# A change to a kernel

A Trainium2 kernel in Tile. Each change is traced through the code before it is run; then its result is given, and at the end why.

## The inputs

From the reference program:

~~~python
D_MODEL = 1024
BATCH = 1
SEQ = 512
DEPTH = 1
RET_HEADS = 8
RET_DK = 64
RET_DV = 128
DN_HEADS = 8
DN_DK = 128
DN_DV = 128
CHUNK = 128
SHORT_CONV = 4
FFN_CONV = 3
D_FF = 2816
ROPE_BASE = 10000.0
EPS = 1e-6
GN_EPS = 1e-5
RET_QK = RET_HEADS * RET_DK
RET_V = RET_HEADS * RET_DV
DN_QK = DN_HEADS * DN_DK
DN_V = DN_HEADS * DN_DV
SPLITS = (RET_QK, RET_QK, RET_V, RET_V, DN_QK, DN_QK, DN_V, DN_V, DN_HEADS, DN_HEADS, D_MODEL, D_MODEL)
D_IN = sum(SPLITS)
DN_CONV_CH = 2 * DN_QK + DN_V
kernel_name = "retention_gated_deltanet_convffn_hybrid"
_drawn_inputs = setup_inputs
def setup_inputs(seed: int = 0) -> dict:
    key = jax.random.key(seed)
    ks = jax.random.split(key, 20)
    f32 = jnp.float32
    nrm = lambda k, shape, s: jax.random.normal(k, shape, f32) * s
    dt = jnp.exp(jax.random.uniform(ks[6], (DEPTH, DN_HEADS), f32, np.log(1e-3), np.log(1e-1)))
    return {
        "x": jax.random.normal(ks[0], (BATCH, SEQ, D_MODEL), f32),
        "g_mix": 1.0 + nrm(ks[1], (DEPTH, D_MODEL), 0.05),
        "w_in": nrm(ks[2], (DEPTH, D_MODEL, D_IN), D_MODEL ** -0.5),
        "ret_norm_g": 1.0 + nrm(ks[3], (DEPTH, RET_V), 0.05),
        "dn_conv_w": nrm(ks[4], (DEPTH, SHORT_CONV, DN_CONV_CH), SHORT_CONV ** -0.5),
        "dn_a_log": jnp.log(jax.random.uniform(ks[5], (DEPTH, DN_HEADS), f32, 1.0, 16.0)),
        "dn_dt_bias": dt + jnp.log(-jnp.expm1(-dt)),
        "dn_norm_g": 1.0 + nrm(ks[7], (DEPTH, DN_DV), 0.05),
        "w_ret_br": nrm(ks[8], (DEPTH, RET_V, D_MODEL), RET_V ** -0.5),
        "w_dn_br": nrm(ks[9], (DEPTH, DN_V, D_MODEL), DN_V ** -0.5),
        "w_o": nrm(ks[10], (DEPTH, D_MODEL, D_MODEL), D_MODEL ** -0.5),
        "g_ffn": 1.0 + nrm(ks[11], (DEPTH, D_MODEL), 0.05),
        "w_up": nrm(ks[12], (DEPTH, D_MODEL, 2 * D_FF), D_MODEL ** -0.5),
        "ffn_conv_w": nrm(ks[13], (DEPTH, FFN_CONV, 2 * D_FF), FFN_CONV ** -0.5),
        "ffn_conv_b": nrm(ks[14], (DEPTH, 2 * D_FF), 0.01),
        "w_down": nrm(ks[15], (DEPTH, D_FF, D_MODEL), D_FF ** -0.5),
        "g_final": 1.0 + nrm(ks[16], (D_MODEL,), 0.05),
    }
def setup_inputs(seed=0):
    import zlib
    import numpy as np
    out = dict(_drawn_inputs(seed))
    spreads = {}
    factors = {'ret_norm_g': 3.634, 'dn_norm_g': 3.374, 'ffn_conv_b': 8.0}
    for name, (base, spread) in spreads.items():
        noise = np.random.default_rng([zlib.crc32(name.encode()), seed]).standard_normal(out[name].shape)
        drawn = base * np.exp(spread * noise) if base else spread * noise
        out[name] = __import__('jax').numpy.asarray(drawn.astype(out[name].dtype))
    for name, factor in factors.items():
        out[name] = (out[name] * factor).astype(out[name].dtype)
    return out
~~~

## The kernel

This version passes the check below.

~~~python
import heapq
from contextlib import ExitStack
import numpy as np
import concourse.bacc as bacc
import concourse.bass as bass
import concourse.tile as tile
from concourse import bass_utils, mybir
F32 = mybir.dt.float32
F32R = mybir.dt.float32r
AF = mybir.ActivationFunctionType
ALU = mybir.AluOpType
PSUM = bass.MemoryType.PSUM
DRAM = bass.MemoryType.DRAM
P = 128
T = 512
D = 1024
NT = T // P
KT = D // P
H = 8
RDK = 64
DFF = 2816
NF = DFF // P
EPS = 1e-6
GN_EPS = 1e-5
DK_SCALE = 128 ** -0.5
RQ, RK, RV, RG, DQ, DK_, DV_, DZ, DB, GR, GD = (
    0, 512, 1024, 2048, 3072, 4096, 5120, 6144, 7168, 7184, 8208)
P_CW, P_RG, P_DG, P_FW, P_FB, P_BA, P_GM, P_GF, P_N = 0, 96, 104, 105, 237, 281, 409, 417, 425
C_ID, C_U, C_QD, C_VD, C_GC, C_RC, C_RS, C_N = 0, 128, 256, 768, 776, 780, 1036, 1292
def weight_blocks():
    b = []
    for h in range(H):
        b += [("c", "w_in", o + h * P) for o in (DK_, DQ, DV_)]
    for o in (RQ, RK, RV, RV + 512):
        b += [("r", "w_in", 2 * i, o) for i in range(4)]
    b += [("c", "w_in", DZ + c * P) for c in range(8)]
    b += [("c", "w_in", RG + c * P) for c in range(8)]
    for c in range(8):
        b += [("c", "w_in", GD + c * P), ("c", "w_in", GR + c * P),
              ("c", "w_dn_br", c * P), ("c", "w_ret_br", c * P)]
    for o in (0, 512):
        b += [("r", "w_o", 2 * i, o) for i in range(4)]
    for j in range(NF):
        b += [("c", "w_up", j * P), ("c", "w_up", DFF + j * P)]
    for o in (0, 512):
        b += [("r", "w_down", 2 * i, o) for i in range(NF // 2)]
    return b
BLOCKS = weight_blocks()
class Order:
    HOP = 0.2
    def __init__(self):
        self.clock = 0.0
        self.free = {}
        self.tasks = []
        self.n = 0
        self.now = None
        self.done = None
    def issue(self, engine, us):
        at = self.clock if self.now is None else self.now
        self.done = self.free[engine] = max(self.free.get(engine, 0.0), at) + us
    def product(self, us):
        self.clock += us
        self.done = self.clock
    def spawn(self, gen, after=0.0):
        self.n += 1
        heapq.heappush(self.tasks, ((self.clock if self.now is None else self.now) + after, self.n, gen))
    def poll(self):
        while self.tasks and self.tasks[0][0] <= self.clock:
            at, _, gen = heapq.heappop(self.tasks)
            self.now, self.done = at, None
            try:
                more = next(gen) or 0.0
                at = (at if self.done is None else self.done + self.HOP) + more
                self.n += 1
                heapq.heappush(self.tasks, (at, self.n, gen))
            except StopIteration:
                pass
            self.now = None
    def hold(self, cond):
        while not cond():
            self.clock = max(self.clock, self.tasks[0][0])
            self.poll()
TABLES = (AF.Exp, AF.Silu, AF.Sigmoid)
class Engine:
    def __init__(self, order, name, engine, cost):
        self.order, self.name, self.engine, self.cost = order, name, engine, cost
        self.table = None
    def __getattr__(self, op):
        f = getattr(self.engine, op)
        def call(out, *args, **kw):
            n = 1
            for d in out.shape[1:]:
                n *= d
            us = self.cost(n) + (0.09 if "accum_out" in kw else 0.0)
            if len(args) > 1 and args[1] in TABLES and args[1] != self.table:
                self.table = args[1]
                us += 1.3
            self.order.issue(self.name, us)
            return f(out, *args, **kw)
        return call
class Products:
    def __init__(self, order, engine):
        self.order, self.engine = order, engine
    def matmul(self, out, lhsT, rhs, start, stop):
        m = max(lhsT.shape[-1], out.shape[-1])
        if lhsT.dtype == F32R:
            self.order.product(max(256, out.shape[-1]) / 2400)
        else:
            self.order.product(max(2 * m, 4 * out.shape[-1], 64) / 2400)
        self.engine.matmul(out, lhsT, rhs, start=start, stop=stop)
    def transpose(self, out, in_, identity):
        self.order.product(0.108)
        self.engine.transpose(out, in_, identity)
def body(nc, tc, ctx, io):
    sp = nc.sync
    order = Order()
    spawn, poll, hold = order.spawn, order.poll, order.hold
    vec = Engine(order, "vec", nc.vector, lambda n: 0.08 + 0.00104 * n)
    act = Engine(order, "act", nc.scalar, lambda n: 0.12 + 0.00085 * n)
    pool = Engine(order, "pool", nc.gpsimd, lambda n: 0.3 + 0.001 * n)
    pe = Products(order, nc.tensor)
    const = ctx.enter_context(tc.tile_pool(name="const", bufs=1))
    heap = ctx.enter_context(tc.tile_pool(name="heap", bufs=1))
    wp = ctx.enter_context(tc.tile_pool(name="wp", bufs=1))
    mini = ctx.enter_context(tc.tile_pool(name="mini", bufs=1))
    psp = ctx.enter_context(tc.tile_pool(name="psp", bufs=8, space=PSUM))
    dram = ctx.enter_context(tc.tile_pool(name="dram", bufs=1, space=DRAM))
    mix = ExitStack()
    small = mix.enter_context(tc.tile_pool(name="small", bufs=1))
    late = []
    HEAP, HEAP2, RAWB, WB = 62, 20, 3, 4
    def S(name, dt=F32):
        return heap.tile([P, T], dt, name=name, tag="s", bufs=HEAP)
    def S2(name, dt=F32):
        return late[0].tile([P, T], dt, name=name, tag="s2", bufs=HEAP2)
    def s4(name, n=4, bufs=16):
        return mini.tile([P, n], F32, name=name, tag=f"n{n}", bufs=bufs)
    def PS(name):
        return psp.tile([P, T], F32, name=name, tag="ps")
    def v3(ap, n=4):
        return ap.rearrange("p (n f) -> p n f", n=n)
    def bc(ap, f=P):
        return ap.unsqueeze(2).to_broadcast([ap.shape[0], ap.shape[1], f])
    def ck(n, f=P):
        return slice(n * f, (n + 1) * f)
    PW = 0.6
    raws, ready = {}, {}
    count = dict(fetch=0, split=0, take=0)
    def fetch():
        i = count["fetch"]
        if i < len(BLOCKS):
            raws[i] = wp.tile([P, D], F32, name="wraw", tag="wraw", bufs=RAWB)
            sp.dma_start(raws[i], io["w"][i])
            count["fetch"] += 1
    def weights():
        i = count["split"]
        if i == len(BLOCKS):
            return
        count["split"] += 1
        while i not in raws:
            yield 0.3
        raw = raws.pop(i)
        hi = wp.tile([P, D], F32R, name="whi", tag="whi", bufs=WB)
        act.copy(hi, raw)
        yield
        lo = wp.tile([P, D], F32R, name="wlo", tag="wlo", bufs=WB)
        vec.tensor_tensor(lo, raw, hi.bitcast(F32), ALU.subtract)
        ready[i] = (hi, lo)
        yield
        fetch()
    def take(kind):
        i = count["take"]
        count["take"] += 1
        assert BLOCKS[i][0] == kind
        hold(lambda: i in ready)
        hi, lo = ready.pop(i)
        n = 8 if kind == "c" else 2
        return v3(hi, n), v3(lo, n)
    def used():
        spawn(weights(), 0.1)
    def mm3(ps, whi, wlo, xhi, xlo, start, stop):
        pe.matmul(ps, whi, xhi, start=start, stop=False)
        pe.matmul(ps, whi, xlo, start=False, stop=False)
        pe.matmul(ps, wlo, xhi, start=False, stop=stop)
    def dense_c(x, name):
        whi, wlo = take("c")
        ps = PS(name)
        for k in range(KT):
            mm3(ps, whi[:, k], wlo[:, k], x[0][k], x[1][k], k == 0, k == KT - 1)
            poll()
        used()
        return ps
    def dense_c_halves(x, names, ready_half):
        ws = [take("c") for _ in names]
        pss = [PS(n) for n in names]
        for hf in range(2):
            c = ck(hf, 256)
            for w, ps in zip(ws, pss):
                for k in range(KT):
                    hold(lambda: ready_half(hf, k))
                    mm3(ps[:, c], w[0][:, k], w[1][:, k], x[0][k][:, c], x[1][k][:, c], k == 0, k == KT - 1)
                    poll()
                if hf:
                    used()
        return pss
    def dense_r(pss, x, k0=0, nb=4, last=KT, done=None, groups=(range(NT),)):
        blocks = {}
        for ts in groups:
            for i in range(nb):
                if i not in blocks:
                    blocks[i] = take("r")
                whi, wlo = blocks[i]
                hold(lambda: x[1][k0 + 2 * i + 1] is not None)
                for t in ts:
                    for kk in range(2):
                        k = k0 + 2 * i + kk
                        mm3(pss[t], x[0][k][:, ck(t)], x[1][k][:, ck(t)], whi[:, kk], wlo[:, kk],
                            k == 0, k == last - 1)
                        poll()
                    if done and i == nb - 1:
                        spawn(done(t))
                if ts is groups[-1]:
                    used()
    cst = const.tile([P, 256], F32, name="cst")
    cst2 = small.tile([P, C_N - 256], F32, name="cst2")
    prm = const.tile([P, P_N], F32, name="prm")
    ident = cst[:, C_ID:C_ID + P]
    umask = cst[:, C_U:C_U + P]
    ones = const.tile([P, P], F32, name="ones")
    vec.memset(ones, 1.0)
    mhalf = const.tile([P, 4], F32, name="mhalf")
    vec.memset(mhalf, -0.5)
    def rsqrt(out, ms):
        pool.tensor_tensor(out, ms, mhalf[:, :out.shape[1]], ALU.pow)
    def load_rows(src, n, S=S):
        g = [S(f"{n}{i}") for i in range(2)]
        for i in range(2):
            sp.dma_start(g[i], src[ck(i, T)].partition_broadcast(P))
        return g
    def row_scale(ssq, out):
        r = s4("rs", 1)
        vec.scalar_tensor_tensor(r, ssq[:, :1], EPS, ssq[:, 1:], ALU.add, ALU.add)
        yield
        rsqrt(out, r)
    def half_ssq(ssq, i, half, junk):
        if i == 0:
            act.activation(junk, half, AF.Square, scale=1.0 / 32.0, accum_out=ssq[:, i:i + 1])
        else:
            vec.scalar_tensor_tensor(junk, half, 1.0 / 1024.0, half, ALU.mult, ALU.mult, accum_out=ssq[:, i:i + 1])
    def split(dst_hi, dst_lo, src, scale=None):
        if scale is None:
            act.copy(dst_hi, src)
            yield
            vec.tensor_tensor(dst_lo, src, dst_hi.bitcast(F32), ALU.subtract)
        else:
            act.activation(dst_hi, src, AF.Identity, scale=scale)
            yield
            vec.scalar_tensor_tensor(dst_lo, src, scale, dst_hi.bitcast(F32), ALU.mult, ALU.subtract)
    def transpose4(src, name):
        pt = PS(name)
        for n in range(NT):
            pe.transpose(pt[:, ck(n)], src[:, ck(n)], ident)
        return pt
    xv = io["x"].rearrange("(t p) d -> t p d", p=P)
    x_in = [[S(f"x{t}{i}") for i in range(2)] for t in range(NT)]
    alog = const.tile([P, H], F32, name="alog")
    dtb = const.tile([P, H], F32, name="dtb")
    for t in range(NT):
        for i in range(2):
            sp.dma_start(x_in[t][i], xv[t, :, ck(i, T)])
        if t == 0:
            sp.dma_start(cst, io["cst"][:, :256])
        if t == 1:
            sp.dma_start(prm, io["prm"])
            fetch()
    for i in range(1, RAWB):
        fetch()
    sp.dma_start(alog, io["dn_a_log"].partition_broadcast(P))
    sp.dma_start(dtb, io["dn_dt_bias"].partition_broadcast(P))
    sp.dma_start(cst2, io["cst"][:, 256:])
    xs_all = [None] * NT
    def norm_in(t):
        xs = [S(f"xs{t}{i}") for i in range(2)]
        ssq = s4("ssqx", 2)
        for i in range(2):
            half_ssq(ssq, i, x_in[t][i], xs[i])
        yield
        rr = s4("rr", 1)
        yield from row_scale(ssq, rr)
        yield
        vec.tensor_scalar(xs[0], x_in[t][0], rr, None, ALU.mult)
        act.activation(xs[1], x_in[t][1], AF.Identity, scale=rr)
        xs_all[t] = xs
    for t in range(NT):
        spawn(norm_in(t), (3.4, 4.9, 8.0, 9.5)[t])
    ba_hi = const.tile([P, 8 * 16], F32R, name="ba_hi")
    ba_lo = const.tile([P, 8 * 16], F32R, name="ba_lo")
    spawn(split(ba_hi, ba_lo, prm[:, P_BA:P_BA + P]), 5.5)
    ba_hi, ba_lo = v3(ba_hi, 8), v3(ba_lo, 8)
    for i in range(WB):
        spawn(weights(), (7.6, 11.5, 13.0, 14.5)[i])
    uhi = [S(f"uhi{k}", F32R) for k in range(KT)]
    ulo = [S(f"ulo{k}", F32R) for k in range(KT)]
    u = (uhi, ulo)
    u_ready = set()
    def u_split(hf, k, pt):
        yield from split(uhi[k][:, ck(hf, 256)], ulo[k][:, ck(hf, 256)], pt, prm[:, P_GM + k:P_GM + k + 1])
        u_ready.add((hf, k))
    def u_half(hf):
        while not (xs_all[2 * hf] and xs_all[2 * hf + 1]):
            yield 0.1
        yield 0.6
        for k2 in range(KT // 2):
            pt = PS("pt")
            for kk in range(2):
                k = 2 * k2 + kk
                for t in range(2):
                    pe.transpose(pt[:, ck(2 * kk + t)], xs_all[2 * hf + t][k // 4][:, ck(k % 4)], ident)
            for kk in range(2):
                spawn(u_split(hf, 2 * k2 + kk, pt[:, ck(kk, 256)]))
            yield 0.3
    for hf in range(2):
        spawn(u_half(hf), 4.0 + 4.0 * hf)
    def t48(name):
        return const.tile([P, NT, H], F32, name=name)
    def hn(name):
        return const.tile([P, H, NT], F32, name=name)
    def flat(a):
        return a.rearrange("p h n -> p (h n)")
    beta, G, eG, egl, ekd = hn("beta"), hn("G"), hn("eG"), hn("egl"), hn("ekd")
    g_dram = dram.tile([32, P], F32, name="g_dram")
    e_dram = dram.tile([32, P], F32, name="e_dram")
    have = set()
    def decays(pba):
        ba_c = const.tile([16, T], F32, name="ba_c")
        act.copy(ba_c, pba[:16])
        yield
        pbt = PS("pbt")
        for t in range(NT):
            pe.transpose(pbt[:, ck(t, 16)], ba_c[:, ck(t)], ident[:16, :16])
        ba = const.tile([P, NT, 16], F32, name="ba")
        e = const.tile([P, NT, 16], F32, name="e")
        ea = const.tile([P, H], F32, name="ea")
        yield
        act.activation(ea, alog, AF.Exp)
        vec.tensor_copy(ba, pbt[:, :64].rearrange("p (t c) -> p t c", c=16))
        vec.tensor_tensor(ba[:, :, 8:], ba[:, :, 8:], dtb.unsqueeze(1).to_broadcast([P, NT, H]), ALU.add)
        vec.scalar_tensor_tensor(e, ba, -1.0, ba, ALU.mult, ALU.min)
        yield
        act.activation(e, e, AF.Exp)
        yield
        z, z2, pl = t48("z"), t48("z2"), t48("pl")
        ec = e[:, :, 8:]
        vec.tensor_scalar(z, ec, 2.0, None, ALU.add)
        vec.reciprocal(z, z)
        vec.tensor_tensor(z, z, ec, ALU.mult)
        vec.tensor_tensor(z2, z, z, ALU.mult)
        vec.tensor_scalar(pl, z2, 2.0 / 17.0, 2.0 / 15.0, ALU.mult, ALU.add)
        for m in (13, 11, 9, 7, 5, 3, 1):
            vec.tensor_tensor(pl, pl, z2, ALU.mult)
            vec.tensor_scalar(pl, pl, 2.0 / m, None, ALU.add)
        vec.tensor_tensor(pl, pl, z, ALU.mult)
        vec.scalar_tensor_tensor(pl, ba[:, :, 8:], 0.0, pl, ALU.max, ALU.add)
        gneg = hn("gneg")
        vec.scalar_tensor_tensor(gneg.rearrange("p h n -> p n h"), pl, -1.0,
                                 ea.unsqueeze(1).to_broadcast([P, NT, H]), ALU.mult, ALU.mult)
        num, den = t48("num"), t48("den")
        vec.scalar_tensor_tensor(num, ba[:, :, :8], 0.0, e[:, :, :8], ALU.is_ge, ALU.max)
        vec.tensor_scalar(den, e[:, :, :8], 1.0, None, ALU.add)
        vec.reciprocal(den, den)
        vec.tensor_tensor(beta.rearrange("p h n -> p n h"), num, den, ALU.mult)
        yield 1.0
        pg = PS("pg")
        pe.matmul(pg[:, :32], umask, flat(gneg), start=True, stop=True)
        pe.matmul(pg[:, 32:64], ones, flat(gneg), start=True, stop=True)
        yield
        gl = hn("gl")
        vec.tensor_copy(flat(G), pg[:, :32])
        vec.tensor_copy(flat(gl), pg[:, 32:64])
        vec.tensor_tensor(ekd, gl, G, ALU.subtract)
        yield
        act.activation(eG, G, AF.Exp)
        act.activation(egl, gl, AF.Exp)
        act.activation(ekd, ekd, AF.Exp)
        yield
        pgt = PS("pgt")
        pe.transpose(pgt[:32, :P], flat(G), ident)
        pe.transpose(pgt[:32, P:2 * P], flat(eG), ident)
        yield
        gt = const.tile([32, 2 * P], F32, name="gt")
        vec.tensor_copy(gt, pgt[:32, :2 * P])
        sp.dma_start(g_dram, gt[:, :P])
        sp.dma_start(e_dram, gt[:, P:])
        have.add("G")
    em, egb = {}, {}
    def row_of(d, h):
        return d[4 * h:4 * h + 4, :].rearrange("n f -> (n f)").partition_broadcast(P)
    def decay_tiles(hs):
        while "G" not in have:
            yield 0.3
        for h in hs:
            spawn(decay_tile(h))
            yield 0.7
    def decay_tile(h):
        gb = S(f"gb{h}")
        sp.dma_start(gb, row_of(g_dram, h))
        yield 5.0 if h < GH else 2.6
        for n in range(NT):
            vec.tensor_scalar(gb[:, ck(n)], gb[:, ck(n)], G[:, h, n:n + 1], None, ALU.subtract)
        vec.scalar_tensor_tensor(gb, gb, -1.0, gb, ALU.mult, ALU.min)
        yield
        act.activation(gb, gb, AF.Exp)
        em[h] = gb
    def conv_silu(ps, ci, name):
        w = prm[:, P_CW + 4 * ci:P_CW + 4 * ci + 4]
        acc = S(name)
        act.activation(acc, ps, AF.Identity, scale=w[:, 3:4])
        yield
        for j in (2, 1, 0):
            s = 3 - j
            vec.scalar_tensor_tensor(acc[:, s:], ps[:, :T - s], w[:, j:j + 1], acc[:, s:], ALU.mult, ALU.add)
        yield
        act.activation(acc, acc, AF.Silu)
        yield
        return acc
    GH = 4
    NS = GH * NT
    NP = 4 * NS
    tts = [small.tile([P, NT, P], F32, name=f"tt{i}") for i in range(GH)]
    tas = [small.tile([P, NT, 64], F32, name=f"ta{i}") for i in range(GH)]
    def clear():
        for tl in tts + tas:
            pool.memset(tl, 0.0)
            yield 3.0
    spawn(clear(), 30.0)
    a_dram = [dram.tile([4, GH, NT, 32, 32], F32, name=f"a_dram{g}") for g in range(2)]
    x_dram = [dram.tile([4, GH, NT, 32, 32], F32, name=f"x_dram{g}") for g in range(2)]
    R32 = [ck(b, 32) for b in range(4)]
    heads = [dict(h=h, got=set()) for h in range(H)]
    def k_front(hd, ps):
        h = hd["h"]
        kT = hd["kT"] = yield from conv_silu(ps, 8 + h, f"k{h}")
        yield PW
        pkk = PS("pkk")
        for n in range(NT):
            pe.matmul(pkk[:, ck(n)], kT[:, ck(n)], kT[:, ck(n)], start=True, stop=True)
        yield
        A = hd["A"] = S(f"A{h}")
        ssk = s4("ssk")
        for n in range(NT):
            vec.scalar_tensor_tensor(A[:, ck(n)], pkk[:, ck(n)], 1.0, ident, ALU.mult, ALU.mult,
                                     accum_out=ssk[:, n:n + 1])
        vec.tensor_scalar(ssk, ssk, EPS, None, ALU.add)
        rk = s4("rk")
        yield
        rsqrt(rk, ssk)
        yield
        while h not in em:
            yield 0.3
        c1, c2, s = (mini.tile([P, 4], F32, name=n, tag=n, bufs=10) for n in ("c1", "c2", "sr"))
        vec.tensor_tensor(c1, beta[:, h], rk, ALU.mult)
        vec.tensor_tensor(s, c1, rk, ALU.mult)
        vec.scalar_tensor_tensor(c2, s, -1.0, eG[:, h], ALU.mult, ALU.mult)
        for n in range(NT):
            vec.scalar_tensor_tensor(A[:, ck(n)], pkk[:, ck(n)], s[:, n:n + 1], em[h][:, ck(n)], ALU.mult, ALU.mult)
        yield
        pool.affine_select(v3(em[h]), v3(em[h]), [[0, NT], [1, P]], ALU.is_ge, 0.0, base=0, channel_multiplier=-1)
        hd["c1"], hd["c2"] = c1, c2
        yield
        for b in range(4):
            sp.dma_start(a_dram[h // GH][b, h % GH].rearrange("n i j -> i n j"), v3(A)[R32[b], :, R32[b]])
        hd["got"].add("k")
    def q_front(hd, ps):
        h = hd["h"]
        qT = hd["qT"] = yield from conv_silu(ps, h, f"q{h}")
        yield PW
        pqt = transpose4(qT, "pqt")
        yield
        ssq = s4("ssqq")
        junk = S("junk")
        for n in range(NT):
            act.activation(junk[:, ck(n)], pqt[:, ck(n)], AF.Square, accum_out=ssq[:, n:n + 1])
        yield
        vec.tensor_scalar(ssq, ssq, EPS, None, ALU.add)
        rq = s4("rq")
        yield
        rsqrt(rq, ssq)
        yield
        rqs = hd["rqs"] = mini.tile([P, 4], F32, name="rqs", tag="rqs", bufs=10)
        vec.tensor_scalar(rqs, rq, DK_SCALE, None, ALU.mult)
        while "k" not in hd["got"]:
            yield 0.3
        gb = S(f"egb{h}")
        sp.dma_start(gb, row_of(e_dram, h))
        pqk = PS("pqk")
        for n in range(NT):
            pe.matmul(pqk[:, ck(n)], hd["kT"][:, ck(n)], qT[:, ck(n)], start=True, stop=True)
        yield
        hd["attn"] = em.pop(h)
        vec.tensor_tensor(hd["attn"], pqk, hd["attn"], ALU.mult)
        yield 1.5
        vec.tensor_tensor(qT, qT, gb, ALU.mult)
        hd["got"].add("q")
    def v_front(hd, ps):
        vT = yield from conv_silu(ps, 16 + hd["h"], f"v{hd['h']}")
        while "k" not in hd["got"]:
            yield 0.3
        yield PW
        pvt = transpose4(vT, "pvt")
        yield
        hd["vtok"] = S(f"vtok{hd['h']}")
        vec.tensor_tensor(v3(hd["vtok"]), v3(pvt), bc(hd["c1"]), ALU.mult)
        hd["got"].add("v")
    def solve(g):
        group = heads[g * GH:(g + 1) * GH]
        while not all("k" in hd["got"] for hd in group):
            yield 0.3
        while g > 0 and not all("o" in hd["got"] for hd in heads[(g - 1) * GH:g * GH]):
            yield 0.3
        sa = [heap.tile([P, 32, 16], F32, name=f"sa{i}", tag="s", bufs=HEAP) for i in range(2)]
        adv = a_dram[g].rearrange("b h n i j -> (b h n) i j")
        for i in range(2):
            sp.dma_start(sa[i][:NP], adv[:, :, ck(i, 16)])
        xx = small.tile([P, 32, 32], F32, name="xx", tag="xx", bufs=1)
        tmp = small.tile([P, 32, 32], F32, name="xtmp", tag="xtmp", bufs=1)
        pool.memset(xx[:NP], 0.0)
        pool.memset(xx.rearrange("p a b -> p (a b)")[:NP, ::33], 1.0)
        yield 6.0
        for j in range(31):
            shp = [NP, j + 1, 31 - j]
            a = sa[j // 16][:NP, j + 1:, j % 16].unsqueeze(1).to_broadcast(shp)
            tv, xv_ = tmp[:NP, :j + 1, j + 1:], xx[:NP, :j + 1, j + 1:]
            vec.tensor_tensor(tv, a, xx[:NP, :j + 1, j:j + 1].to_broadcast(shp), ALU.mult)
            vec.tensor_tensor(xv_, xv_, tv, ALU.subtract)
            yield
        sp.dma_start(x_dram[g].rearrange("b h n i j -> (b h n) (i j)"), xx[:NP].rearrange("p a b -> p (a b)"))
        for i, hd in enumerate(group):
            for b in range(4):
                sp.dma_start(tts[i][R32[b], :, R32[b]], x_dram[g][b, i].rearrange("n j i -> j n i"))
        yield 6.5
        for i, hd in enumerate(group):
            spawn(solve_up(hd, i), i * 1.0)
    def solve_up(hd, i):
        tt, ta, A = tts[i], tas[i], v3(hd["A"])
        R = R32
        for b, c in ((0, 0), (1, 1), (2, 0)):
            vec.transpose(ta[R[b], :, ck(c, 32)], tt[R[b], :, R[b]])
        pm, pn = PS("pm0"), PS("pn0")
        for n in range(NT):
            c = ck(n, 32)
            pe.matmul(pm[:32, c], A[R[1], n, R[0]], tt[R[1], n, R[1]], start=True, stop=True)
            pe.matmul(pn[:32, c], A[R[3], n, R[2]], tt[R[3], n, R[3]], start=True, stop=True)
        yield
        m1 = S("m1")
        vec.tensor_scalar(m1[R[0], :128], pm[:32, :128], -1.0, None, ALU.mult)
        vec.tensor_scalar(m1[R[2], :128], pn[:32, :128], -1.0, None, ALU.mult)
        yield PW
        pm, pn = PS("pm1"), PS("pn1")
        for n in range(NT):
            c = ck(n, 32)
            pe.matmul(pm[:32, c], ta[R[0], n, :32], m1[R[0], c], start=True, stop=True)
            pe.matmul(pn[:32, c], ta[R[2], n, :32], m1[R[2], c], start=True, stop=True)
            pe.matmul(pm[:32, ck(8 + n, 32)], m1[R[0], c], ta[R[0], n, :32], start=True, stop=True)
        yield
        act.copy(tt[R[0], :, R[1]], v3(pm[:32, :128]))
        act.copy(tt[R[2], :, R[3]], v3(pn[:32, :128]))
        act.copy(ta[R[1], :, :32], v3(pm[:32, 256:384]))
        yield 0.3
        pm = PS("pm2")
        for n in range(NT):
            pe.matmul(pm[:64, ck(n, 64)], A[64:, n, :64], tt[64:, n, 64:], start=True, stop=True)
        pkt = transpose4(hd["kT"], "pkt")
        yield
        vec.tensor_scalar(m1[:64, 128:384], pm[:64, :256], -1.0, None, ALU.mult)
        hd["ktok"] = S(f"ktok{hd['h']}")
        vec.tensor_tensor(v3(hd["ktok"]), v3(pkt), bc(ekd[:, hd["h"]]), ALU.mult)
        yield 0.3
        pm = PS("pm3")
        for n in range(NT):
            pe.matmul(pm[:64, ck(n, 64)], ta[:64, n], m1[:64, 128 + n * 64:192 + n * 64], start=True, stop=True)
        yield
        act.copy(tt[:64, :, 64:], v3(pm[:64, :256]))
        while not {"q", "v"} <= hd["got"]:
            yield 0.3
        yield 0.3
        yield from scan(hd, i)
    doT = {}
    def scan(hd, i):
        h = hd["h"]
        o = S(f"o{h}")
        ssqo = s4("ssqo")
        st = None
        for n in range(NT):
            c = ck(n)
            ps = v3(PS("psc"))
            R = hd["vtok"][:, c]
            if n > 0:
                pe.matmul(ps[:, 0], hd["kT"][:, c], st, start=True, stop=True)
                yield
                R = small.tile([P, P], F32, name="R", tag="R", bufs=5)
                vec.scalar_tensor_tensor(R, ps[:, 0], hd["c2"][:, n:n + 1], hd["vtok"][:, c], ALU.mult, ALU.add)
                yield
            pe.matmul(ps[:, 1], tts[i][:, n], R, start=True, stop=True)
            yield
            vn = small.tile([P, P], F32, name="vn", tag="vn", bufs=5)
            act.copy(vn, ps[:, 1])
            yield
            if n < NT - 1:
                pe.matmul(ps[:, 3], hd["ktok"][:, c], vn, start=True, stop=True)
            if n > 0:
                pe.matmul(ps[:, 2], hd["qT"][:, c], st, start=True, stop=False)
            pe.matmul(ps[:, 2], hd["attn"][:, c], vn, start=(n == 0), stop=True)
            yield
            if n < NT - 1:
                sn = small.tile([P, P], F32, name="Sn", tag="Sn", bufs=8)
                if n == 0:
                    vec.tensor_copy(sn, ps[:, 3])
                else:
                    vec.scalar_tensor_tensor(sn, st, egl[:, h, n:n + 1], ps[:, 3], ALU.mult, ALU.add)
                st = sn
            act.activation(o[:, c], ps[:, 2], AF.Identity, scale=hd["rqs"][:, n:n + 1])
            spawn(scan_ssq(o[:, c], ssqo[:, n:n + 1]), 0.4)
            yield
        yield 0.8
        ms = s4("mso")
        vec.tensor_scalar(ms, ssqo, 1.0 / P, EPS, ALU.mult, ALU.add)
        r = s4("ro")
        yield
        rsqrt(r, ms)
        yield
        vec.tensor_tensor(v3(o), v3(o), bc(r), ALU.mult)
        hd["got"].add("o")
        yield PW
        pt = transpose4(o, "pot")
        yield
        d = S(f"doT{h}")
        act.activation(d, pt, AF.Identity, scale=prm[:, P_DG:P_DG + 1])
        doT[h] = d
    def scan_ssq(o, ssq):
        junk = small.tile([P, P], F32, name="junk", tag="junk", bufs=2)
        act.activation(junk, o, AF.Square, accum_out=ssq)
        yield
    rc = cst2[:, C_RC - 256:C_RC].rearrange("p (t c) -> p t c", t=NT)
    rs = cst2[:, C_RS - 256:C_RS].rearrange("p (t c) -> p t c", t=NT)
    qdec = cst2[:, C_QD - 256:C_QD - 256 + T]
    vdec = cst2[:, C_VD - 256:C_VD - 248]
    gch = cst2[:, C_GC - 256:C_GC - 252]
    rqT, rkT, krot = [None] * NT, [None] * NT, [None] * NT
    rv = [[None, None] for _ in range(NT)]
    def rotary(ps, t, name):
        def hv(a):
            return a.rearrange("p (h c) -> p h c", c=64)
        x, y = S(name), S("roty")
        v, yv = hv(ps), hv(y)
        vec.tensor_tensor(hv(x), v, rc[:, t].unsqueeze(1).to_broadcast([P, 8, 64]), ALU.mult)
        vec.tensor_tensor(yv[:, :, :32], v[:, :, 32:], rs[:, t, :32].unsqueeze(1).to_broadcast([P, 8, 32]), ALU.mult)
        vec.tensor_tensor(yv[:, :, 32:], v[:, :, :32], rs[:, t, 32:].unsqueeze(1).to_broadcast([P, 8, 32]), ALU.mult)
        vec.tensor_tensor(x, x, y, ALU.add)
        return x
    def rq_front(pss):
        def done(t):
            x = rotary(pss[t], t, "qrot")
            yield PW
            pt = transpose4(x, "prqT")
            yield
            q = S(f"rqT{t}")
            vec.tensor_tensor(q, pt, qdec, ALU.mult)
            rqT[t] = v3(q)
        return done
    def rk_front(pss):
        def done(t):
            x = rotary(pss[t], t, f"krot{t}")
            yield PW
            pt = transpose4(x, "prkT")
            yield
            k = S(f"rkT{t}")
            act.copy(k, pt)
            rkT[t], krot[t] = v3(k), v3(x)
        return done
    def rv_front(c):
        def of(pss):
            def done(t):
                v = S(f"rv{t}{c}")
                vec.tensor_tensor(v3(v), v3(pss[t]), bc(vdec[:, 4 * c:4 * c + 4]), ALU.mult)
                rv[t][c] = v
                yield
            return done
        return of
    roT = {}
    states = {}
    def ret_scores(h):
        hp, e = divmod(h, 2)
        r = ck(e, 64)
        ps = PS("prs")
        for n in range(NT):
            pe.matmul(ps[:, ck(n)], rkT[n][r, hp], rqT[n][r, hp], start=True, stop=True)
        yield
        sT = S("sT")
        vec.tensor_tensor(v3(sT), v3(ps), umask.unsqueeze(1).to_broadcast([P, NT, P]), ALU.mult)
        return sT
    def ret_state(hp):
        sts = states[hp] = [None]
        for n in range(NT - 1):
            vv = rv[n][hp // 2][:, slice((2 * hp % 4) * P, (2 * hp % 4 + 2) * P)]
            pk = PS("pkv")
            pe.matmul(pk[:, :256], krot[n][:, hp], vv, start=True, stop=True)
            yield
            st = small.tile([P, P], F32, name="rS", tag="rS", bufs=7)
            for e in range(2):
                r = ck(e, 64)
                if n == 0:
                    vec.tensor_copy(st[r], pk[r, ck(e)])
                else:
                    vec.tensor_tensor(st[r], pk[r, ck(e)], sts[n][r], ALU.add)
            yield
            act.activation(st, st, AF.Identity, scale=gch[:, hp:hp + 1])
            sts.append(st)
            yield
    def ret_out(h, sT):
        hp, e = divmod(h, 2)
        r = ck(e, 64)
        po = PS("pro")
        st6 = small.tile([P, NT, 6], F32, name="st6", tag="st6", bufs=4)
        mv = small.tile([P, NT, 2], F32, name="mv", tag="mv", bufs=4)
        for n in range(NT):
            vv = rv[n][hp // 2][:, ck(h % 4)]
            pe.matmul(po[:, ck(n)], sT[:, ck(n)], vv, start=True, stop=(n == 0))
            if n > 0:
                pe.matmul(po[:, ck(n)], rqT[n][r, hp], states[hp][n][r], start=False, stop=True)
        yield
        for n in range(NT):
            vec.bn_stats(st6[:, n], po[:, ck(n)])
        for n in range(NT):
            vec.bn_aggr(mv[:, n], st6[:, n])
        rr, var = s4("rgn"), s4("rvar")
        vec.tensor_scalar(var, mv[:, :, 1], GN_EPS, None, ALU.add)
        yield
        rsqrt(rr, var)
        yield
        ro = S("ro")
        for n in range(NT):
            vec.tensor_scalar(ro[:, ck(n)], po[:, ck(n)], mv[:, n, 0:1], rr[:, n:n + 1], ALU.subtract, ALU.mult)
        yield PW
        pt = transpose4(ro, "proT")
        yield
        d = S(f"roT{h}")
        act.activation(d, pt, AF.Identity, scale=prm[:, P_RG + h:P_RG + h + 1])
        roT[h] = d
    def ret_back():
        while any(a is None for a in (*rqT, *rkT, *(b for a in rv for b in a))):
            yield 0.3
        for hp in range(4):
            sTs = []
            for h in (2 * hp, 2 * hp + 1):
                sTs.append((yield from ret_scores(h)))
            yield from ret_state(hp)
            for h in (2 * hp, 2 * hp + 1):
                spawn(ret_out(h, sTs[h % 2]))
                yield 2.0
            yield 1.0
    pba = PS("pba")
    def ba_half(hf):
        c = ck(hf, 256)
        for k in range(KT):
            while (hf, k) not in u_ready:
                yield 0.2
            mm3(pba[:16, c], ba_hi[:, k], ba_lo[:, k], uhi[k][:, c], ulo[k][:, c], k == 0, k == KT - 1)
        if hf:
            spawn(decays(pba), 0.2)
    for hf in range(2):
        spawn(ba_half(hf), 8.0 * hf + 4.0)
    spawn(decay_tiles(range(GH)))
    for h, hd in enumerate(heads):
        if h == GH - 1:
            spawn(decay_tiles(range(GH, H)))
        fronts = (k_front, q_front, v_front)
        names = ("pk", "pq", "pv")
        if h == 0:
            pss = dense_c_halves(u, names[:2], lambda hf, k: (hf, k) in u_ready)
            for f, ps in zip(fronts, pss):
                spawn(f(hd, ps))
            fronts, names = fronts[2:], names[2:]
        for f, n in zip(fronts, names):
            spawn(f(hd, dense_c(u, n)))
        if h % GH == GH - 1:
            spawn(solve(h // GH))
    for front in (rq_front, rk_front, rv_front(0), rv_front(1)):
        pss = [PS("pr") for _ in range(NT)]
        dense_r(pss, u, done=front(pss))
    spawn(ret_back())
    dd, rr_ = ([None] * 8, [None] * 8), ([None] * 8, [None] * 8)
    def gate_out(ps, c, src, x, name):
        sz = S("sz")
        act.activation(sz, ps, AF.Silu)
        while c not in src:
            yield 0.3
        yield
        vec.tensor_tensor(sz, sz, src.pop(c), ALU.mult)
        hi, lo = S(f"{name}h{c}", F32R), S(f"{name}l{c}", F32R)
        yield
        yield from split(hi, lo, sz)
        x[0][c], x[1][c] = hi, lo
    for src, x, name in ((doT, dd, "dd"), (roT, rr_, "rr")):
        for c in range(8):
            spawn(gate_out(dense_c(u, "pz"), c, src, x, name))
    hold(lambda: not order.tasks)
    mix.close()
    late.append(ctx.enter_context(tc.tile_pool(name="heap2", bufs=1, reuse_waits="tile")))
    m = ([None] * 8, [None] * 8)
    def merge(c, sgs, pys):
        for sg, py in zip(sgs, pys):
            vec.tensor_tensor(sg, sg, py, ALU.mult)
        vec.tensor_tensor(sgs[0], sgs[0], sgs[1], ALU.add)
        hi, lo = S2(f"mh{c}", F32R), S2(f"ml{c}", F32R)
        yield
        yield from split(hi, lo, sgs[0])
        m[0][c], m[1][c] = hi, lo
    def sigmoid(sg, ps):
        act.activation(sg, ps, AF.Sigmoid)
        yield
    for c in range(8):
        sgs, pys = [], []
        for _ in range(2):
            ps = dense_c(u, "pgate")
            sg = S2("sg")
            spawn(sigmoid(sg, ps))
            sgs.append(sg)
        for x in (dd, rr_):
            pys.append(dense_c(x, "py"))
        spawn(merge(c, sgs, pys))
    hold(lambda: not order.tasks)
    h1 = [[S(f"h1_{t}{i}") for i in range(2)] for t in range(NT)]
    for t in range(NT):
        for i in range(2):
            sp.dma_start(h1[t][i], xv[t, :, ck(i, T)])
    u2hi = [S(f"u2hi{k}", F32R) for k in range(KT)]
    u2lo = [S(f"u2lo{k}", F32R) for k in range(KT)]
    ssqs = [s4("ssq1", 2) for _ in range(NT)]
    def o_done(pss, i):
        def done(t):
            vec.tensor_tensor(h1[t][i], pss[t], h1[t][i], ALU.add)
            yield
            junk = S("junk")
            half_ssq(ssqs[t], i, h1[t][i], junk)
            if i == 0:
                return
            yield
            rr = s4("rr", 1)
            yield from row_scale(ssqs[t], rr)
            yield
            for i2 in range(2):
                xs = S("hs")
                vec.tensor_scalar(xs, h1[t][i2], rr, None, ALU.mult)
                spawn(u2_out(t, i2, xs), 0.6 * (i2 + 1))
        return done
    u2_ready = set()
    def u2_out(t, k4, xs):
        pt = transpose4(xs, "pt")
        yield
        for kk in range(4):
            k = 4 * k4 + kk
            spawn(u2_split(t, k, pt[:, ck(kk)]))
    def u2_split(t, k, ps):
        yield from split(u2hi[k][:, ck(t)], u2lo[k][:, ck(t)], ps, prm[:, P_GF + k:P_GF + k + 1])
        u2_ready.add((t, k))
    for i in range(2):
        pss = [PS("po") for _ in range(NT)]
        dense_r(pss, m, done=o_done(pss, i), groups=((0, 1), (2, 3)) if i else (range(NT),))
    u2 = (u2hi, u2lo)
    def ffn_conv(ps, ci):
        w = prm[:, P_FW + 3 * ci:P_FW + 3 * ci + 3]
        acc = S2("acc")
        act.activation(acc, ps, AF.Identity, scale=w[:, 2:3], bias=prm[:, P_FB + ci:P_FB + ci + 1])
        yield
        for j in (1, 0):
            s = 2 - j
            vec.scalar_tensor_tensor(acc[:, s:], ps[:, :T - s], w[:, j:j + 1], acc[:, s:], ALU.mult, ALU.add)
        yield
        return acc
    aa = ([None] * NF, [None] * NF)
    gate = {}
    def ffn_a(j, ps):
        a = yield from ffn_conv(ps, j)
        act.activation(a, a, AF.Silu)
        gate[j] = a
        yield
    def ffn_b(j, ps):
        b = yield from ffn_conv(ps, NF + j)
        while j not in gate:
            yield 0.3
        vec.tensor_tensor(b, gate.pop(j), b, ALU.mult)
        SA = S if j < 15 else S2
        hi, lo = SA(f"ah{j}", F32R), SA(f"al{j}", F32R)
        yield
        yield from split(hi, lo, b)
        aa[0][j], aa[1][j] = hi, lo
    def u2_half(hf, k):
        return (2 * hf, k) in u2_ready and (2 * hf + 1, k) in u2_ready
    pss = dense_c_halves(u2, ("pa", "pb", "pa"), u2_half)
    spawn(ffn_a(0, pss[0]))
    spawn(ffn_b(0, pss[1]))
    spawn(ffn_a(1, pss[2]))
    spawn(ffn_b(1, dense_c(u2, "pb")))
    for j in range(2, NF):
        spawn(ffn_a(j, dense_c(u2, "pa")))
        spawn(ffn_b(j, dense_c(u2, "pb")))
    hold(lambda: aa[1][NF - 3] is not None)
    gfin = load_rows(io["g_final"], "gfin")
    ov = io["out"].rearrange("(t p) d -> t p d", p=P)
    ssqf = [s4("ssqf", 2) for _ in range(NT)]
    def f_done(pss, i):
        def done(t):
            vec.tensor_tensor(h1[t][i], pss[t], h1[t][i], ALU.add)
            yield
            junk = S("junk")
            act.activation(junk, h1[t][i], AF.Square, scale=1.0 / 32.0, accum_out=ssqf[t][:, i:i + 1])
            hg[t][i] = S("hg")
            vec.tensor_tensor(hg[t][i], h1[t][i], gfin[i], ALU.mult)
            if i == 0:
                return
            yield
            rr = s4("rr", 1)
            yield from row_scale(ssqf[t], rr)
            yield
            act.activation(hg[t][0], hg[t][0], AF.Identity, scale=rr)
            vec.tensor_scalar(hg[t][1], hg[t][1], rr, None, ALU.mult)
            for k in range(2):
                sp.dma_start(ov[t, :, ck(k, T)], hg[t][k])
        return done
    hg = [[None, None] for _ in range(NT)]
    for i in range(2):
        pss = [PS("pd") for _ in range(NT)]
        dense_r(pss, aa, 0, NF // 2, NF, f_done(pss, i))
    hold(lambda: not order.tasks)
def constants():
    f8 = np.float64
    idx = np.arange(P, dtype=f8)
    c = np.zeros((P, C_N), np.float32)
    c[:, C_ID:C_ID + P] = np.eye(P)
    c[:, C_U:C_U + P] = idx[:, None] <= idx[None, :]
    gamma = 1.0 - 2.0 ** (-5.0 - np.arange(H, dtype=f8))
    qd = gamma[:, None] ** (idx[None, :] + 1.0) * RDK ** -0.5
    for hp in range(4):
        for e in range(2):
            c[64 * e:64 * e + 64, C_QD + hp * P:C_QD + (hp + 1) * P] = qd[2 * hp + e]
            c[64 * e:64 * e + 64, C_GC + hp] = gamma[2 * hp + e] ** P
    c[:, C_VD:C_VD + H] = gamma[None, :] ** -(idx[:, None] + 1.0)
    inv = (np.float32(10000.0) ** (-np.arange(0, RDK, 2, dtype=np.float32) / np.float32(RDK))).astype(np.float32)
    ang = (np.arange(T, dtype=np.float32)[:, None] * inv[None, :]).astype(f8)
    cos = np.concatenate([np.cos(ang)] * 2, 1).reshape(NT, P, RDK).transpose(1, 0, 2)
    sin = np.concatenate([-np.sin(ang), np.sin(ang)], 1).reshape(NT, P, RDK).transpose(1, 0, 2)
    c[:, C_RC:C_RC + 256] = cos.reshape(P, 256)
    c[:, C_RS:C_RS + 256] = sin.reshape(P, 256)
    return c
def pack_weights(ws):
    w = np.empty((len(BLOCKS), P, D), np.float32)
    for i, b in enumerate(BLOCKS):
        if b[0] == "c":
            m = ws[b[1]][:, b[2]:b[2] + P].reshape(KT, P, P)
        else:
            m = ws[b[1]][b[2] * P:(b[2] + 2) * P, b[3]:b[3] + 512].reshape(2, P, 512)
        w[i] = m.transpose(1, 0, 2).reshape(P, D)
    return w
def pack_params(g_mix, g_ffn, dn_conv_w, ret_norm_g, dn_norm_g, ffn_conv_w, ffn_conv_b, w_in):
    p = np.empty((P, P_N), np.float32)
    p[:, P_GM:P_GM + 8] = g_mix.reshape(KT, P).T
    p[:, P_GF:P_GF + 8] = g_ffn.reshape(KT, P).T
    p[:, P_CW:P_CW + 96] = dn_conv_w.T.reshape(24, P, 4).transpose(1, 0, 2).reshape(P, 96)
    p[:, P_RG:P_RG + 8] = ret_norm_g.reshape(8, P).T
    p[:, P_DG] = dn_norm_g
    p[:, P_FW:P_FW + 132] = ffn_conv_w.T.reshape(44, P, 3).transpose(1, 0, 2).reshape(P, 132)
    p[:, P_FB:P_FB + 44] = ffn_conv_b.reshape(44, P).T
    p[:, P_BA:P_BA + P] = w_in[:, DB:DB + 16].reshape(KT, P, 16).transpose(1, 0, 2).reshape(P, P)
    return p
def kernel(**inputs):
    a = {k: np.asarray(v) for k, v in inputs.items()}
    ws = {k: a[k][0] for k in ("w_in", "w_dn_br", "w_ret_br", "w_o", "w_up", "w_down")}
    arrays = {
        "x": np.ascontiguousarray(a["x"][0]),
        "w": pack_weights(ws),
        "prm": pack_params(a["g_mix"][0], a["g_ffn"][0], a["dn_conv_w"][0], a["ret_norm_g"][0], a["dn_norm_g"][0],
                           a["ffn_conv_w"][0], a["ffn_conv_b"][0], ws["w_in"]),
        "cst": constants(),
        "g_final": np.ascontiguousarray(a["g_final"]),
        "dn_a_log": np.ascontiguousarray(a["dn_a_log"][0]),
        "dn_dt_bias": np.ascontiguousarray(a["dn_dt_bias"][0]),
    }
    nc = bacc.Bacc("TRN2", target_bir_lowering=False, num_devices=1, dynamic_dma_scratch_size=64)
    io = {k: nc.dram_tensor(k, v.shape, F32, kind="ExternalInput").ap() for k, v in arrays.items()}
    io["out"] = nc.dram_tensor("out", (T, D), F32, kind="ExternalOutput").ap()
    with tile.TileContext(nc) as tc:
        with ExitStack() as ctx:
            et = mybir.EngineType
            ctx.enter_context(tc.manual_schedule(engines={et.PE, et.Activation, et.DVE, et.Pool}))
            body(nc, tc, ctx, io)
    r = bass_utils.run_bass_kernel_spmd(nc, [arrays], core_ids=[0])
    return r.results[0]["out"].reshape(1, T, D)
~~~

## The check

Each version is built for the chip and then run in the instruction-level simulator with its race detector on. The run must end, and the outputs must be finite and agree with the reference within bounds. A version can fail by a data race, a semaphore race, a deadlock, NaN or inf, wrong values, a read of memory that it has not written, or a refusal by the build. The simulator fills memory that was never written with NaN and refuses most reads of bytes that still belong to an earlier tile. Tile gives a tile its slot at its first write; tiles of one tag take their slots in the order in which the code first writes them, while other ready work may be reordered; a deadlock over slots is found when the kernel is built. The race detector takes semaphore waits and drains, with what follows from them, as order. Queue order serves between TensorE's matmuls and transposes, except in the row-tile case below; on another engine it does not order a compute instruction's write after an earlier compute instruction's read, whatever the distance. It also counts as data races, when nothing orders them, two engines on one PSUM bank and 32-partition quadrant, reads included; two matmuls from different row tiles of one tiling mode into one bank and quadrant; and two Pool instructions in which different Q7 cores both read or both write the same 16 partitions, the cores being counted from each operand's start partition. A wait on an engine's compute instruction covers its earlier compute instructions. Most reads of SBUF or PSUM bytes last written under another tensor's name are refused, padding included.

## Change 1, to the kernel above

~~~diff
--- before.py
+++ after.py
@@ -327,7 +327,7 @@
         return const.tile([P, H, NT], F32, name=name)
     def flat(a):
         return a.rearrange("p h n -> p (h n)")
-    beta, G, eG, egl, ekd = hn("beta"), hn("G"), hn("eG"), hn("egl"), hn("ekd")
+    beta, G, nG, eG, egl, ekd = (hn(n) for n in ("beta", "G", "nG", "eG", "egl", "ekd"))
     g_dram = dram.tile([32, P], F32, name="g_dram")
     e_dram = dram.tile([32, P], F32, name="e_dram")
     have = set()
@@ -377,6 +377,7 @@
         gl = hn("gl")
         vec.tensor_copy(flat(G), pg[:, :32])
         vec.tensor_copy(flat(gl), pg[:, 32:64])
+        vec.tensor_scalar(nG, G, -1.0, None, ALU.mult)
         vec.tensor_tensor(ekd, gl, G, ALU.subtract)
         yield
         act.activation(eG, G, AF.Exp)
@@ -406,10 +407,9 @@
         sp.dma_start(gb, row_of(g_dram, h))
         yield 5.0 if h < GH else 2.6
         for n in range(NT):
-            vec.tensor_scalar(gb[:, ck(n)], gb[:, ck(n)], G[:, h, n:n + 1], None, ALU.subtract)
-        vec.scalar_tensor_tensor(gb, gb, -1.0, gb, ALU.mult, ALU.min)
-        yield
-        act.activation(gb, gb, AF.Exp)
+            act.activation(gb[:, ck(n)], gb[:, ck(n)], AF.Abs, bias=nG[:, h, n:n + 1])
+        act.activation(gb, gb, AF.Exp, scale=-1.0)
+        yield
         em[h] = gb
     def conv_silu(ps, ci, name):
         w = prm[:, P_CW + 4 * ci:P_CW + 4 * ci + 4]
@@ -441,15 +441,21 @@
         h = hd["h"]
         kT = hd["kT"] = yield from conv_silu(ps, 8 + h, f"k{h}")
         yield PW
+        pkt = transpose4(kT, "pkt")
         pkk = PS("pkk")
         for n in range(NT):
             pe.matmul(pkk[:, ck(n)], kT[:, ck(n)], kT[:, ck(n)], start=True, stop=True)
-        yield
+        yield -0.8
         A = hd["A"] = S(f"A{h}")
+        ktok = hd["ktok"] = S(f"ktok{h}")
         ssk = s4("ssk")
         for n in range(NT):
-            vec.scalar_tensor_tensor(A[:, ck(n)], pkk[:, ck(n)], 1.0, ident, ALU.mult, ALU.mult,
-                                     accum_out=ssk[:, n:n + 1])
+            act.activation(A[:, ck(n)], pkt[:, ck(n)], AF.Square, accum_out=ssk[:, n:n + 1])
+        while "G" not in have:
+            yield 0.3
+        for n in range(NT):
+            act.activation(ktok[:, ck(n)], pkt[:, ck(n)], AF.Identity, scale=ekd[:, h, n:n + 1])
+        yield -0.9
         vec.tensor_scalar(ssk, ssk, EPS, None, ALU.add)
         rk = s4("rk")
         yield
@@ -509,7 +515,8 @@
         pvt = transpose4(vT, "pvt")
         yield
         hd["vtok"] = S(f"vtok{hd['h']}")
-        vec.tensor_tensor(v3(hd["vtok"]), v3(pvt), bc(hd["c1"]), ALU.mult)
+        for n in range(NT):
+            act.activation(hd["vtok"][:, ck(n)], pvt[:, ck(n)], AF.Identity, scale=hd["c1"][:, n:n + 1])
         hd["got"].add("v")
     def solve(g):
         group = heads[g * GH:(g + 1) * GH]
@@ -539,7 +546,7 @@
                 sp.dma_start(tts[i][R32[b], :, R32[b]], x_dram[g][b, i].rearrange("n j i -> j n i"))
         yield 6.5
         for i, hd in enumerate(group):
-            spawn(solve_up(hd, i), i * 1.0)
+            spawn(solve_up(hd, i), i * 5.0)
     def solve_up(hd, i):
         tt, ta, A = tts[i], tas[i], v3(hd["A"])
         R = R32
@@ -569,11 +576,8 @@
         pm = PS("pm2")
         for n in range(NT):
             pe.matmul(pm[:64, ck(n, 64)], A[64:, n, :64], tt[64:, n, 64:], start=True, stop=True)
-        pkt = transpose4(hd["kT"], "pkt")
         yield
         vec.tensor_scalar(m1[:64, 128:384], pm[:64, :256], -1.0, None, ALU.mult)
-        hd["ktok"] = S(f"ktok{hd['h']}")
-        vec.tensor_tensor(v3(hd["ktok"]), v3(pkt), bc(ekd[:, hd["h"]]), ALU.mult)
         yield 0.3
         pm = PS("pm3")
         for n in range(NT):
~~~

### Trace

1. The hunks, in order.
 - Hunk 1 adds `nG`, [128, 8, 4] F32 in `const`, 128 bytes per partition.
 - Hunk 2 adds `vec.tensor_scalar(nG, G, -1.0, ...)` in `decays`.
 - Hunk 3, in `decay_tile`: four ScalarE `Abs` with bias `nG[:, h, n:n+1]`, then `Exp` with scale -1.0.
 - Hunk 4, in `k_front`: `pkt` (tag "ps") and `ktok` (tag "s", 62 slots) move here. `A` takes the junk output of `Square`, `ssk` comes from its accumulator, and there are two negative yields.
 - Hunk 5: `vtok` comes from four ScalarE activations with scale `c1`.
 - Hunk 6: `solve_up` stagger goes from 1.0 to 5.0.
 - Hunk 7: `pkt` and `ktok` leave `solve_up`.

2. Decay values. The old form gives min(-(g-G), g-G) = -|g-G|, then exp. The new form gives |g + nG| with nG = -G, then exp(-1.0·). These are equal. `nG` is written before `have.add("G")`, and `decay_tiles` waits for "G", so the write is emitted first and Tile orders the pair. The Trainium skill's ScalarE page computes `func(scale*in+bias)` with per-partition operands and lists abs in every table set. `em[h] = gb` follows the `Exp`. This closes.

3. Is `ssk` still the norm? `pkt[:, ck(n)]` is kT's chunk transposed: token on the partition, 128 channels free. Square with `accum_out` sums k² over the channels, which is the diagonal of `pkk`. EPS is added afterwards as before. `A` holds junk squares until `vec.scalar_tensor_tensor(A[:, ck(n)], pkk..., em[h]...)` overwrites all four chunks, and no reader stands between. The same tile carries both writes, so the order is tracked. This closes.

4. `ktok` = `pkt` × `ekd[:, h, n:n+1]`, one scale per token, as the old broadcast did. Is `ekd` final? `act.activation(ekd, ekd, AF.Exp)` is emitted before `have.add("G")`, and the new loop `while "G" not in have` precedes the read. `vtok` scales by `c1[:, n:n+1]`, written before "k" is in `got`, which `v_front` awaits. Both read PSUM on ScalarE and write F32 SBUF. All legal.

5. The negative yields. `at` becomes done + 0.2 - 0.8. The heap accepts an earlier time and the generator still emits in its own order, so only the interleaving moves. Waits on data are Tile's.

6. PSUM, 8 slots. `pkt` and `pkk` of head 0 are held until "G" and em[0]. Even with one of `pba`, `pbt`, `pg`, `pgt`, which come one after another, one or two dense banks and a short-lived `pqt`, that is about 6. `pkk` waited for em before too. No cycle shows here.

7. Tag "s" has 62 slots. `ktok` used to be born in `solve_up`; it is now born in `k_front` and lives until the scan. Per head after the fronts: kT, qT, attn (= em), A, vtok, ktok = 6, formerly 5. `uhi` and `ulo` hold 16 until the gates. With all eight heads fronted and none retired: 16 + 48 = 64 > 62, where the old figure was 56. The question is whether head 0 retires before head 7's fronts. Only the `Order` clock decides that.

8. Pace of the heads. One `dense_c` is 24 × 512/2400 = 5.12, three give 15.4. PE work in the fronts: 4 transposes (0.43) for k, q and v each, and 4 products of 0.213 for pkk and pqk: 3.0. A head takes 18.4. Head 0's dense work ends near 36: its weights come near 14, then pk/pq, `ba_half` and the transposes bring about 29, then pv. So k3 ends near 80, head 3 near 91, k7 near 152, q7 near 158, v7 near 165.

9. Pace of `solve(0)`. It starts when head 3 has "k", near 93; memset and `yield 6.0` bring about 100. Each of 31 trips issues two vec ops: j=0 has n=31, j=15 has n=256, j=30 has n=31; mean n 176, so 0.53 per trip. Other vec work per head: weights 3.4, convolutions 5.5, A 0.85, attn and qT 1.2, small ops 0.6, about 11.6 in 18.4, or 63 percent. A trip on a shared vec takes about 0.53/0.37 = 1.4, so the loop ends near 145. `yield 6.5` brings about 152. The new `i * 5.0` starts heads 0..3 at 152, 157, 162, 167.

10. Retirement of head 0. `solve_up` takes about 7, and `scan` has four steps in the first chunk and six in each of the other three, about 10. kT, qT, attn, vtok and ktok of head 0 have their last readers near 169; heads 1 to 3 near 174, 179, 184.

11. Count at the q7 convolution, near 159: u 16; heads 0..3 6 each = 24 (head 0's A gives way to `m1` and `o`); heads 4..6 18; head 7 has em7, kT, A and ktok = 4, since `decay_tiles(range(GH, H))` makes em7 early. The total is 62. `acc = S("q7")` is the 63rd, and `vtok` of head 7 comes later. To fit, head 0 would have to retire about 10 sooner, which the vec load of step 9 does not allow; the estimate has some slack, so this is likely rather than certain.

12. Is an overrun only a wait? The 63rd tile's first write is `act.activation(acc, ps, ...)`. It needs a slot; those of head 0's `attn` and `ktok`, for example, have as last reader a PE product in head 0's scan, emitted later. That product reads `vn`, written by `act.copy(vn, ps[:, 1])`, behind the blocked activation on ScalarE, whose order `manual_schedule` fixes. The two wait on each other: a slot cycle found at build.

13. Second pressure point, group 1: u 16, six tiles for four heads 24, doT 4, rqT, rkT and krot 12 = 56. Then come rv 4, `m1` and `o`, again near 62, with the 5.0 stagger delaying releases. Mini tags: c1, c2 and rqs have 10 slots for 8 heads, fine. `tts` reuse is still guarded by "o" of the earlier group.

14. Weighing. Values, operands and data order close. The only exposed quantity is slot lifetime: four extra early `ktok` for group 0, more for group 1, and slower retirement, against an unchanged `HEAP` of 62. The hand clock puts the need slightly above 62 near head 7. The forecast is a deadlock over "s" slots at build, with doubt because the clock is estimated to some ten microseconds.

Verdict before the run: it deadlocks (chance of passing: 42 in 100).

### Result

The version deadlocked.

~~~text
DeadlockException: Deadlock detected!
Tile q7_1988 (needed by I-1989, InstActivation from kernel.py::99) is waiting for a slot of tag 's' of pool 'heap' (bufs=62); all of that tag's slots are held by A0_590, A1_798, A2_926, A3_1206, A4_1338, A5_1539, A6_1743, A7_1956, gb0_546, gb1_551, gb2_558, gb3_580, gb4_1010, gb5_1023, gb6_1031, gb7_1038, k0_505, k1_666, k2_864, k3_1091, k4_1249, k5_1494, k6_1682, k7_1903, ktok0_591, ktok1_799, ktok2_927, ktok3_1207, ktok4_1339, ktok5_1540, ktok6_1744, ktok7_1957, q0_507, q1_730, q2_951, q3_1132, q4_1353, q5_1559, q6_1764, uhi0_115, uhi1_116, uhi2_117, uhi3_118, uhi4_119, uhi5_120, uhi6_121, u [cut]
Tile wraw_2051 (needed by I-2052, InstDMACopy from kernel.py::153) is waiting for a slot of tag 'wraw' (without tag= or offset=, a tile's tag is its name) of pool 'wp' (bufs=3); all of that tag's slots are held by wraw_1830, wraw_1875, wraw_1952.
If the tiles on a line above must be live at the same time, raise bufs= for their tag or give some of them another tag.
  line 995, in kernel: with tile.TileContext(nc) as tc:
~~~

## Trying a fix

Steps 7, 11 and 12 found this fault. The message matches them: `q7` asks for a 63rd tag `s` slot under `bufs=62`, while `ktok0` to `ktok7` stand among the holders; the cut remainder is likely `uhi7`, `ulo` and `vtok`. Creation of `ktok` belongs in `solve_up`, and releases need shorter spacing.

~~~diff
--- before.py
+++ after.py
@@ -448,13 +448,8 @@
         yield -0.8
         A = hd["A"] = S(f"A{h}")
-        ktok = hd["ktok"] = S(f"ktok{h}")
         ssk = s4("ssk")
         for n in range(NT):
             act.activation(A[:, ck(n)], pkt[:, ck(n)], AF.Square, accum_out=ssk[:, n:n + 1])
-        while "G" not in have:
-            yield 0.3
-        for n in range(NT):
-            act.activation(ktok[:, ck(n)], pkt[:, ck(n)], AF.Identity, scale=ekd[:, h, n:n + 1])
-        yield -0.9
+        yield
         vec.tensor_scalar(ssk, ssk, EPS, None, ALU.add)
         rk = s4("rk")
@@ -547,5 +542,5 @@
         yield 6.5
         for i, hd in enumerate(group):
-            spawn(solve_up(hd, i), i * 5.0)
+            spawn(solve_up(hd, i), i * 2.0)
     def solve_up(hd, i):
         tt, ta, A = tts[i], tas[i], v3(hd["A"])
@@ -577,5 +572,9 @@
         for n in range(NT):
             pe.matmul(pm[:64, ck(n, 64)], A[64:, n, :64], tt[64:, n, 64:], start=True, stop=True)
-        yield
+        pkt = transpose4(hd["kT"], "pkt")
+        yield
+        hd["ktok"] = S(f"ktok{hd['h']}")
+        for n in range(NT):
+            act.activation(hd["ktok"][:, ck(n)], pkt[:, ck(n)], AF.Identity, scale=ekd[:, hd["h"], n:n + 1])
         vec.tensor_scalar(m1[:64, 128:384], pm[:64, :256], -1.0, None, ALU.mult)
         yield 0.3
~~~

Eight early `ktok` tiles go, so the fronts need 16 + 40 = 56 slots plus short-lived ones; in `solve_up`, `ktok` takes over as `A` dies. ScalarE still does the scaling, at the price of four repeated transposes per head. Values are unchanged. The remaining risk is timing: `rv`, `sT` and group 1 come near 62 slots, and scans beside four `dense_r` banks come near 8 PSUM banks. The 2.0 stagger balances both. Chance of passing: 66 in 100.

The patched version passed the check.

The run confirms that the patch as a whole, with the late `ktok`, the 2.0 stagger and a plain `yield` for `yield -0.9`, clears the build and keeps the values within the bounds; the patched version was not run on a chip. It cures the fault. Squares, decays and `ktok` scaling stay on ScalarE; given up are the single transpose of `kT` per head and part of the 5.0 stagger. Neither the late `ktok` nor the 2.0 was tested alone, so "releases need shorter spacing" and "balances both" are not proven. Head 0 starts with a delay of 0 under either stagger. The left-out names were guessed.

## Why change 1 failed

By the check, a tile takes its slot at its first write, and a deadlock over slots is found at build. A slot is free again only after the tile's last access. Under the manual schedule, a write that waits for a slot must not stand ahead, on its own engine, of work that the release depends on.

Before the change, `ktok` was first written in `solve_up`, after the last products that read the same head's `A`. A head that was only fronted therefore held no `ktok` slot, which left room in the tag for the last fronts. The change writes `ktok` in `k_front`, so eight of them stood among the 62 holders when `q7` was to be written, and head 0's release needs ScalarE work that is ordered behind that write. The `wraw_2051` line likely follows from the same stop, since `act.copy(hi, raw)` is ScalarE work too.

On a chip. The build stops while the instructions are being ordered, so no program exists and nothing reaches a chip.

The trace in hindsight. The forecast was right. Steps 7, 11 and 12 decided it, and the total in step 11 is what the message reports. One aside in step 11 is false: "head 0's A gives way to `m1` and `o`". `A0_590` is still held, and neither `m1` nor `o` stands in the printed, sorted part where it would fall; the total is unchanged. So `solve_up` of head 0 had not written `m1` before `q7`, although the times of steps 9 and 11, 152 and 159, put it first. Step 13 counts four `rv` tiles, where the two `rv_front` fronts make eight between them.

The times in steps 8 to 10 are hand estimates. The result settles the doubt left in step 11: head 0 had not retired. The second pressure point of step 13 was never reached in the failing version. The patched version passes that point, but with late `ktok` tiles and a 2.0 stagger, so it does not show whether the original change would have failed there.

To carry over. When a change moves a tile's first write earlier in a manually scheduled kernel, count the live tiles of its tag at the busiest front, and check whether anything that their release depends on, directly or through another engine, is emitted behind the blocked write on that write's engine.
